# A change to a kernel

A Trainium2 kernel in raw Bass. Each change is traced through the code before it is run; then its result is given, and at the end why.

## The inputs

From the reference program:

~~~python
D_MODEL = 1024
BATCH = 1
SEQ = 1024
DEPTH = 2
CTX_LEN = 256
GRID_W = 64
NORM_EPS = 1e-6
MLSTM_WIDTH = 512
MLSTM_HEADS = 4
MLSTM_HEAD_DIM = MLSTM_WIDTH // MLSTM_HEADS
MLSTM_CHUNK = 64
RWKV_WIDTH = 512
RWKV_HEAD_DIM = 64
RWKV_HEADS = RWKV_WIDTH // RWKV_HEAD_DIM
RWKV_DECAY_LORA = 64
RWKV_ICLR_LORA = 64
RWKV_LN_EPS = 64e-5
HGRN_WIDTH = 512
HGRN_HEADS = 4
HGRN_CHUNK = 32
HYENA_WIDTH = 512
HYENA_BANDS = 16
HYENA_POS_DIM = 1 + 2 * HYENA_BANDS
HYENA_FILTER_HIDDEN = 64
HYENA_SIN_FREQ = 1.0
HYENA_FAST_DECAY = 0.3
HYENA_SLOW_DECAY = 1.5
HYENA_TARGET = 1e-2
HYENA_MOD_SHIFT = 0.05
EVEN_SPLITS = (MLSTM_WIDTH,) * 5 + (4 * MLSTM_HEADS,) + (RWKV_WIDTH,) * 4 + (2 * RWKV_DECAY_LORA, 2 * RWKV_ICLR_LORA)
EVEN_IN = sum(EVEN_SPLITS)
ODD_SPLITS = (HGRN_WIDTH,) * 5 + (HYENA_WIDTH,) * 4
ODD_IN = sum(ODD_SPLITS)
MIX_WIDTH_EVEN = MLSTM_WIDTH + RWKV_WIDTH
MIX_WIDTH_ODD = HGRN_WIDTH + HYENA_WIDTH
kernel_name = 'hybrid_mlstm_rwkv7_hgrn2_hyena_dit'
~~~

The reference program's inputs, by name, type and shape:

~~~text
x: float32 [1, 1024, 1024]
c: float32 [1, 1024]
ctx: float32 [1, 256, 1024]
c_ctx: float32 [1024]
l0_norm_g: float32 [1024]
l0_mod_w: float32 [1024, 3072]
l0_mod_b: float32 [3072]
l0_w_in: float32 [1024, 4880]
l0_w_out: float32 [1024, 1024]
l0_mlstm_conv_w: float32 [3, 1024]
l0_mlstm_gate_b: float32 [16]
l0_mlstm_norm_g: float32 [512]
l0_rwkv_mu: float32 [3, 512]
l0_rwkv_w0: float32 [2, 512]
l0_rwkv_w_up: float32 [2, 64, 512]
l0_rwkv_a0: float32 [2, 512]
l0_rwkv_a_up: float32 [2, 64, 512]
l0_rwkv_k_k: float32 [512]
l0_rwkv_k_a: float32 [512]
l0_rwkv_r_k: float32 [8, 64]
l0_rwkv_ln_w: float32 [512]
l0_rwkv_ln_b: float32 [512]
hgrn_lower_bounds: float32 [2, 512]
l1_norm_g: float32 [1024]
l1_mod_w: float32 [1024, 3072]
l1_mod_b: float32 [3072]
l1_w_in: float32 [1024, 4608]
l1_w_out: float32 [1024, 1024]
l1_hgrn_norm_g: float32 [512]
l1_hyena_short_w: float32 [3, 1536]
l1_hyena_short_b: float32 [1536]
l1_hyena_w1: float32 [33, 64]
l1_hyena_b1: float32 [64]
l1_hyena_w2: float32 [64, 64]
l1_hyena_b2: float32 [64]
l1_hyena_w3: float32 [64, 1024]
l1_hyena_bias: float32 [512]
final_norm_g: float32 [1024]
~~~

## The kernel

This version passes the check below. Parts that the changes do not touch are left out, as marked.

~~~python
from contextlib import ExitStack
import numpy as np
import concourse.bass as bass
from concourse import mybir
F32 = mybir.dt.float32
U32 = mybir.dt.uint32
ALU = mybir.AluOpType
ACT = mybir.ActivationFunctionType
AX = mybir.AxisListType
P = 128
D = 1024
KT = D // P
CTX, LAT = 256, 1024
TOK = CTX + LAT
TILES = TOK // P
CTX_TILES = CTX // P
W = 512
# ... lines 18 to 24 left out
R_HEADS, R_DIM, R_CHUNK = 8, 64, 64
# ... lines 26 to 29 left out
    at, where = 0, {}
# ... lines 31 to 97 left out
    def semaphore(self, name):
        self.in_use.append(self.nc.alloc_semaphore(name=f"{name}_{self.stages}"))
        self.free -= 1
        return self.in_use[-1]
# ... lines 102 to 104 left out
        at, width = CONSTS[name]
        return self.consts[0:rows, at:at + width]
    def param(self, name, i, rows=P):
        at = PARAMS[name][0] + i
        return self.params[0:rows, at:at + 1]
def stage_norm_and_project(p, x, hT, w_dram, raw, qT, kT, values, gate_rows, convolve, first_weight, weight, room, masks, taps, mix_k):
    nc = p.nc
    SLOTS, X_SLOTS, MOD_SLOTS = 2, 5, 4
    MOD, COLS, TURNED = 7, 0, 3
# ... lines 114 to 132 left out
    turned = p.semaphore("norm_turned")
# ... lines 134 to 165 left out
    with ExitStack() as local:
        sb = lambda name, shape: local.enter_context(nc.sbuf_tensor(name, shape, F32))
# ... lines 168 to 176 left out
        with nc.Block() as block:
# ... lines 178 to 281 left out
            def _(act):
# ... lines 283 to 296 left out
                def copy(u):
                    name, j, g = units[u]
                    at, width = GROUPS[g]
                    act.wait_ge(products_ready, u + 1)
                    src = p.psum[:, bank_of[u], 0:width]
                    if name == "v":
                        nc.scalar.copy(values[:, j], p.psum[:, bank_of[u], :].rearrange("p (h n) -> p h n", h=M_HEADS)).then_inc(copied, 1)
                    elif name == "gates":
                        nc.scalar.copy(gate_f[:, at:at + width], src[R_DIM:R_DIM + GATE_ROWS, :])
                        nc.scalar.copy(gate_i[:, at:at + width], src[0:GATE_ROWS, :]).then_inc(copied, 1)
                    else:
                        if name == "k" and g == 0:
                            act.wait_ge(finished, j + 1)
                        nc.scalar.copy(raw[:, j, at:at + width], src).then_inc(copied, 1)
# ... lines 311 to 423 left out
def conv3(nc, then, dst, src, taps):
    before, here, after = taps
# ... lines 426 to 439 left out
        last = p.nc.tensor.transpose(p.psum[:, bank, h * P:(h + 1) * P], y[:, t, h * P:(h + 1) * P], p.const("ident"))
    return last
def turned_chunks(p, y, t, bank):
    part = lambda q: slice(R_DIM * q, R_DIM * q + R_DIM)
    for c in range(2):
        for j in range(WT):
            to = slice(j * P + c * R_CHUNK, j * P + (c + 1) * R_CHUNK)
# ... lines 447 to 450 left out
def stage_turn_back(p, y, tiles, scale, shift, factor, mix, first, offset=0, turn=turned_tile):
    nc = p.nc
    p.begin_stage()
    turned = p.semaphore("back_turned")
# ... lines 455 to 457 left out
    with ExitStack() as local:
        mixT = local.enter_context(nc.sbuf_tensor(f"back_mixT{first}_{len(tiles)}", [P, WT, TOK], F32))
        with nc.Block() as block:
# ... lines 461 to 467 left out
            def _(act):
                for i, t in enumerate(tiles):
                    act.wait_ge(turned, i + 1)
# ... lines 471 to 489 left out
R_CHUNKS = TOK // R_CHUNK
R_PAIRS = R_HEADS // 2
R_LEVELS = 6
# ... lines 493 to 496 left out
def const_rwkv():
    C = R_CHUNK
    s, t = np.arange(C)[:, None], np.arange(C)[None]
    out = []
    for d in range(2):
        before = (s < t) if d == 0 else (s > t)
        upto = (s <= t) if d == 0 else (s >= t)
        cols = [before, upto, upto, before, before.T]
        for n in range(R_LEVELS):
            added = before & ((s >> (n + 1)) == (t >> (n + 1))) & ((s >> n) != (t >> n))
# ... lines 507 to 521 left out
def stage_mlstm(p, hT, w_in, qT, kT, v_aug, work, query_log, masks, cols, carry_wide, y, sums, taps, down, spill, weight, fill_room):
    nc = p.nc
    H, C, R = M_HEADS, M_CHUNK, GATE_ROWS
    BANKS, PIECES, GATE_BEATS, STEP_BEATS = 2, M_PIECES, 20, 6
# ... lines 526 to 536 left out
    steps = [(d, c) for pair in zip(scan_order(0, TILES, CTX_TILES), scan_order(1, TILES, CTX_TILES))
             for d, c in enumerate(pair)]
    N = len(steps)
# ... lines 540 to 544 left out
    SCORES, INSIDE, SHARED, FILL = 1, (2, 4), (4, 6), 6
    two = lambda banks: p.psum[:, banks[0]:banks[1], 0:2 * (P + 1)].rearrange("p b (h n) -> p b h n", h=2)
# ... lines 547 to 558 left out
    with ExitStack() as local:
        sb = lambda name, shape: local.enter_context(nc.sbuf_tensor("m_" + name, shape, F32))
# ... lines 561 to 579 left out
        with nc.Block() as block:
            @block.sync
            def _(sp):
# ... lines 583 to 587 left out
                def load_spread(i):
# ... lines 589 to 592 left out
                    sp.dma_start(spread(i), rows.unsqueeze(0).broadcast_to([P, H, C])).then_inc(spread_loaded[i % 2], 16)
# ... lines 594 to 602 left out
                sp.wait_ge(sig["turned"], 5)
# ... lines 604 to 611 left out
            def _(pe):
# ... lines 613 to 632 left out
                def turn_gates():
                    pe.wait_ge(sig["exps_ready"], 4)
                    for n, row in enumerate((key_log, query_scale, peak, key_scale)):
# ... lines 636 to 638 left out
                        last.then_inc(sig["turned"], 1)
# ... lines 640 to 642 left out
                    last.then_inc(sig["turned"], 1)
# ... lines 644 to 677 left out
                def update(i):
                    d, c = steps[i]
                    pe.wait_ge(sig["scaled"], i + 1)
                    for h in range(H):
                        last = nc.tensor.matmul(head_of(SHARED, h), keys[:, i % 2, h, :], v_aug[:, c, h, :], start=True, stop=True)
                    last.then_inc(sig["update_ready"], 1)
# ... lines 684 to 796 left out
            def _(dve):
# ... lines 798 to 833 left out
                def finish(i):
# ... lines 835 to 849 left out
                    inv = den[:, b, 2, :].unsqueeze(2).broadcast_to([P, H, P])
                    y_c = y[:, c, :].rearrange("p (h n) -> p h n", h=H)
                    if i not in second:
                        nc.vector.tensor_tensor(y_c, num[:, b, :, 0:P], inv, ALU.mult).then_inc(sig["y_ready"], 1)
# ... lines 854 to 883 left out
                before, at_end, whole = small[:, 0, :], small[:, 1, :], small[:, 2, :]
# ... lines 885 to 899 left out
                nc.vector.tensor_tensor(carry[:, :], whole, before, ALU.add).then_inc(sig["logs_ready"], 1)
                shift(1)
                shifted_to[0] = 2
                for n in range(4):
                    dve.wait_ge(sig["turned"], n + 1)
                    nc.vector.tensor_copy(cols[:, n], p.psum[:, n, 0:TILES * R].rearrange("p (c r) -> p c r", r=R)).then_inc(sig["columns_copied"], 1)
                dve.wait_ge(sig["turned"], 5)
# ... lines 907 to 929 left out
        sb = lambda name, shape: local.enter_context(nc.sbuf_tensor(name, shape, F32))
# ... lines 931 to 949 left out
    for q, at in ((0, R_CHUNK), (1, 0)):
# ... lines 951 to 965 left out
def stage_gate_and_prepare(p, hT, free, w_in, y, sums, mix, spill, bonus_dram, operands, down, up, mix_k, chunk_decay, weight, arena, vT,
# ... lines 967 to 971 left out
    PROJECT, TURN, RING, SMALL = 0, 2, 3, 7
# ... lines 973 to 1004 left out
    with ExitStack() as local:
        sb = lambda name, shape: local.enter_context(nc.sbuf_tensor(f"gp_{name}", shape, F32))
# ... lines 1007 to 1019 left out
        with nc.Block() as block:
# ... lines 1021 to 1054 left out
            def _(pe):
# ... lines 1056 to 1095 left out
                def spread_inverse(j):
# ... lines 1097 to 1099 left out
                    for g, (at, width) in enumerate(GROUPS):
                        bank = free_bank("spread", j, g)
# ... lines 1102 to 1110 left out
                def turn(t):
# ... lines 1112 to 1116 left out
                    last.then_inc(sig["turned"], 1)
# ... lines 1118 to 1142 left out
            def _(act):
# ... lines 1144 to 1173 left out
                def copy_inverse(j):
                    act.wait_ge(sig["inverse_turned"], j + 1)
                    nc.scalar.copy(inverse_rows[:, :], p.psum[0:2 * TILES, SMALL, 0:P]).then_inc(sig["inverse_copied"], 1)
# ... lines 1177 to 1182 left out
                def scale_turned(t):
                    act.wait_ge(sig["turned"], t + 1)
# ... lines 1185 to 1332 left out
def stage_rwkv_scan(p, arena, operands, v_dram, vT, own, chunk_decay, y, next_weights, free, bonus_dram):
    nc = p.nc
    C, J = R_CHUNK, R_PAIRS
    HALF = J * C
    TOP = R_LEVELS - 1
    steps = [(d, c) for d in range(2) for c in scan_order(d, R_CHUNKS, CTX // R_CHUNK)]
    N = len(steps)
    TURN_ROUND = N // 2
    direction = lambda b: steps[2 * b][0]
    B = N // 2
# ... lines 1343 to 1347 left out
    turned_masks_loaded = p.semaphore("r_turned_masks_loaded")
# ... lines 1349 to 1351 left out
    strict_ready = p.semaphore("r_strict_ready")
    products_read = p.semaphore("r_products_read")
    strict_read = p.semaphore("r_strict_read")
    level0_ready = p.semaphore("r_level0_ready")
    half_ready = p.semaphore("r_half_ready")
# ... lines 1357 to 1366 left out
    pulled_ready = p.semaphore("r_pulled_ready")
    pulled_copied = p.semaphore("r_pulled_copied")
    u_summed = p.semaphore("r_u_summed")
    u_copied = p.semaphore("r_u_copied")
    update_ready = p.semaphore("r_update_ready")
# ... lines 1372 to 1377 stand in the diff
    with ExitStack() as local:
        sb = lambda name, shape: local.enter_context(nc.sbuf_tensor(f"r_{name}", shape, F32))
        window = scan_window(arena)
        queries, keys = (lambda s: window[:, s % SLOTS, 0]), (lambda s: window[:, s % SLOTS, 1])
        prod = sb("prod", [P, 2, 2, 2, J, 2 * C])
        strict_t = sb("strict_t", [P, 2, 2, J, C])
        inv = sb("inv", [P, 2, 2, 2, J // 2, C])
        lower = sb("lower", [P, 2, J, C])
        half = sb("half", [P, 2, J, C])
        rest, pulled = sb("rest", [P, J, C]), sb("pulled", [P, 2, J, C])
# ... lines 1388 to 1396 stand in the diff
        bank = lambda b: p.psum[:, b, :]
        narrow = lambda a: a.rearrange("p (j n) -> p j n", n=C)
        paired = lambda a: a.rearrange("p (j n) -> p j n", n=P)
        at = lambda lane, j: slice((lane * J + j) * C, (lane * J + j + 1) * C)
        flat = lambda a: a.rearrange("p l j n -> p (l j) n")
        fours = [(lane, jj) for lane in range(2) for jj in range(J // 2)]
        quarters = [(0, 0), (1, 1), (0, 1), (1, 0)]
        four = lambda lane, jj: lane * (J // 2) + jj
        own_inverse = lambda b, lane, j, q: inv[part(q), b % 2, (j % 2) ^ q, lane, j // 2, :]
        pair_bank = lambda which, lane, jj: bank(PAIR + which)[:, four(lane, jj) * C:(four(lane, jj) + 1) * C]
        pair_banks = p.psum[:, PAIR:PAIR + 2, 0:HALF]
        with nc.Block() as block:
            @block.sync
            def _(sp):
                rate, last_queries, last_keys = prepared(free)
                for s, (d, c) in enumerate(steps):
                    if s >= SLOTS:
                        sp.wait_ge(outputs_ready, s - SLOTS + 1)
                    if s == TURN_ROUND:
# ... lines 1416 to 1420 left out
                    if s == R_EARLY + 1:
                        load_values(sp, vT, v_dram, R_EARLY_TOKENS, TOK, v_rest_loaded)
                        sp.dma_start(own[:, 1], p.dram["const_rwkv"][:, R_MASKS:2 * R_MASKS]).then_inc(turned_masks_loaded, 16)
# ... lines 1424 to 1427 left out
                    k = s - TURN_ROUND
# ... lines 1429 to 1438 left out
            def _(pe):
                def strict_products(b, lane):
                    s = 2 * b + lane
                    pe.wait_ge(operands_loaded[s % SLOTS], 16 * (s // SLOTS + 1))
                    if s:
                        pe.wait_ge(strict_read, s)
                    if lane == 0 and b >= 2:
                        pe.wait_ge(keys_copied, 2 * (b - 1))
                    for j, q in both:
                        last = nc.tensor.matmul(bank(STRICT)[part(q), at(lane, j)], queries(s)[part(q), j, q, :],
                                                keys(s)[part(q), j, q, :], start=True, stop=True)
                    last.then_inc(strict_ready, 1)
                def products(b, lane):
                    s = 2 * b + lane
                    if s:
                        pe.wait_ge(products_read, 2 * s)
                    if b:
                        pe.wait_ge(v_copied, 2 * (b - 1) + 1 + lane)
                    for j, q in both:
                        last = nc.tensor.matmul(bank(TURN + q)[:, j * P:(j + 1) * P], keys(s)[part(q), j, :, :],
                                                queries(s)[part(q), j, :, :], start=True, stop=True)
                    last.then_inc(products_ready, 1)
                def turn_keys(b):
                    for lane in range(2):
# ... lines 1463 to 1465 left out
                        if lane == 1:
                            pe.wait_ge(strict_read, min(2 * (b + 2), N))
                        for j in range(J):
                            last = nc.tensor.transpose(bank(KEYS[lane])[:, j * P:(j + 1) * P],
                                                       keys(s)[:, j].rearrange("p k t -> p (k t)"), p.const("ident"))
                        last.then_inc(keys_turned, 1)
                def turn_v(b, lane):
                    s, c = 2 * b + lane, steps[2 * b + lane][1]
                    if s == 0:
                        pe.wait_ge(v_loaded, 32)
                        pe.wait_ge(pads_cleared, 2)
                    if s == R_EARLY:
                        pe.wait_ge(v_rest_loaded, 32)
                    pe.wait_ge(products_read, min(4 * (b + 1) + 2 * lane, 2 * N))
                    if s:
                        pe.wait_ge(v_copied, s)
                    for j in range(J):
                        last = nc.tensor.transpose(bank(TURN + 1)[:, j * P:(j + 1) * P], vT[:, j, c * C:c * C + 2 * C], p.const("ident"))
                    last.then_inc(v_turned, 1)
                def pull(b):
                    pe.wait_ge(v_copied, 2 * (b + 1))
                    pe.wait_ge(state_ready, 2 * b + 1)
                    for lane in range(2):
                        for j, q in both:
                            last = nc.tensor.matmul(bank(CHAIN)[part(q), at(lane, j)], prod[part(1 - q), b % 2, lane, q, j, part(q)],
                                                    uv[part(1 - q), b % 2, lane, q, j, :], start=True, stop=True)
                    last.then_inc(pulled_ready, 1)
                def begin_chunk(b, lane):
# ... lines 1494 to 1496 left out
                    for j, q in both:
                        last = nc.tensor.matmul(bank(CHAIN)[part(q), at(0, j)], queries(s)[part(q), j, q, :], state[part(q), j, :],
                                                start=True, stop=True)
                    last.then_inc(rest_ready, 1)
                def solve_chunk(b, lane):
                    s = 2 * b + lane
                    pe.wait_ge(rest_copied, s + 1)
                    pe.wait_ge(upper_merged, TOP * (b + 1))
                    for j, q in both:
# ... lines 1506 to 1518 stand in the diff
                        last = nc.tensor.matmul(bank(CHAIN)[part(q), at(0, j)], k_tok[:, lane, j, part(q)],
                                                uv[:, b % 2, lane, q, j, :], start=True, stop=True)
                    last.then_inc(update_ready, 1)
                def end_outputs(b, lane):
                    for j, q in both:
                        last = nc.tensor.matmul(bank(OUT)[part(1 - q), at(0, j)], prod[:, b % 2, lane, q, j, part(1 - q)],
                                                uv[:, b % 2, lane, q, j, :], start=False, stop=(j == J - 1))
                    last.then_inc(outputs_ready, 1)
# ... lines 1527 to 1533 stand in the diff
                        for q, r in quarters:
                            last = nc.tensor.matmul(pair_bank(q, lane, jj)[part(r)], strict_t[part(q), b % 2, lane, 2 * jj + r, :],
                                                    own_inverse(b, lane, 2 * jj + r, q), start=True, stop=True)
                    last.then_inc(half_ready, 1)
                def upper_product(b, n):
                    pe.wait_ge(lower_turned, TOP * b + n)
                    pe.wait_ge(half_copied, TOP * b + n)
                    for lane, jj in fours:
                        for q, r in quarters:
                            last = nc.tensor.matmul(pair_bank(q ^ r, lane, jj)[part(q)], lower[part(r), q ^ r, four(lane, jj), :],
                                                    half[part(r), q, four(lane, jj), :], start=True, stop=True)
                    last.then_inc(upper_ready, 1)
# ... lines 1546 to 1593 stand in the diff
            def _(act):
                def copy_half(b, n):
                    act.wait_ge(half_ready, TOP * b + n)
                    if b or n > 1:
                        act.wait_ge(upper_ready, TOP * b + n - 1)
                    nc.scalar.copy(half[:, :, :, :].rearrange("p q f n -> p q (f n)"), pair_banks).then_inc(half_copied, 1)
                def copy_keys(b, lane):
                    act.wait_ge(keys_turned, 2 * b + lane + 1)
                    nc.scalar.copy(k_tok[:, lane], paired(bank(KEYS[lane]))).then_inc(keys_copied, 1)
                def copy_v(b, lane):
                    act.wait_ge(v_turned, 2 * b + lane + 1)
                    for q in range(2):
                        last = nc.scalar.copy(uv[part(1 - q), b % 2, lane, q], paired(bank(TURN + 1))[part(1 - q), :, part(q)])
                    last.then_inc(v_copied, 1)
                def copy_pulled(b):
                    act.wait_ge(pulled_ready, b + 1)
                    if b:
                        act.wait_ge(rest_copied, 2 * b)
                    nc.scalar.copy(flat(pulled[:, :, :, :]), narrow(bank(CHAIN))).then_inc(pulled_copied, 1)
                def copy_u(b, lane):
                    act.wait_ge(u_summed, 2 * b + lane + 1)
# ... lines 1615 to 1659 stand in the diff
                def then(instruction):
# ... lines 1661 to 1683 stand in the diff
                    nc.vector.transpose(lower[:, 0], here[:, 0])
                    for q in range(2):
                        last = nc.vector.transpose(lower[part(1 - q), 1], here[part(q), 1])
                    last.then_inc(lower_turned, 1)
                def merge_upper(b, n):
                    dve.wait_ge(upper_ready, TOP * b + n)
                    nc.vector.copy_predicated(inv[:, b % 2].rearrange("p s l j n -> p s (l j) n"), added_to_pairs(direction(b), n),
                                              pair_banks.rearrange("p r (f n) -> p r f n", n=C)).then_inc(upper_merged, 1)
                def add_rest(b, lane):
# ... lines 1693 to 1695 left out
                    if s:
                        dve.wait_ge(u_summed, s)
                    nc.vector.tensor_tensor(rest[:, :, :], pulled[:, lane], narrow(bank(CHAIN)[:, 0:HALF]), ALU.add).then_inc(rest_copied, 1)
                def update_state(b, lane):
                    s, (d, c) = 2 * b + lane, steps[2 * b + lane]
                    dve.wait_ge(update_ready, s + 1)
                    if s == TURN_ROUND - 1:
                        nc.vector.memset(state[:, :, :], 0.0).then_inc(state_ready, 1)
                        return
# ... lines 1705 to 1758 stand in the diff
    OUT, BONUS, BACK, NORM, MOD = 0, 4, 5, 6, 7
    SHIFT_SCALE, GATE_GROUPS, GATE_SLOTS, COLUMNS = 4, 2, 4, 6
    p.begin_stage()
    names = ("bonus_turned", "added", "centred", "squared", "sums", "roots", "head_normed", "turned_back", "shifted", "mixed",
             "products_ready", "gated", "summed", "squares_ready", "means_ready", "root_ready", "normed",
             "low_turned", "low_copied", "high_turned", "high_copied",
# ... lines 1765 to 1772 left out
    part = lambda q: slice(R_DIM * q, R_DIM * q + R_DIM)
# ... lines 1774 to 1776 left out
    wide = lambda a: a.unsqueeze(2).broadcast_to([P, H, R_DIM])
    gains = p.params[:, PARAMS["l1_norm_g"][0]:][:, 0:KT]
    mod_w = p.dram["l1_mod_w"].rearrange("(p k) n -> p k n", k=KT)
    with ExitStack() as local:
        sb = lambda name, shape: local.enter_context(nc.sbuf_tensor("fin_" + name, shape, F32))
# ... lines 1782 to 1789 left out
        def of_late(*shape):
            size = int(np.prod(shape))
# ... lines 1792 to 1803 left out
        with nc.Block() as block:
# ... lines 1805 to 1845 left out
            def _(pe):
                def turn_bonus(t):
                    pe.wait_ge(bonus_loaded[t % SLOTS], 16 * (t // SLOTS + 1))
                    if t:
                        pe.wait_ge(sig["added"], t)
                    for c in range(2):
                        for j in range(WT):
                            to = slice((c * WT + j) * R_DIM, (c * WT + j + 1) * R_DIM)
# ... lines 1854 to 2012 left out
            def _(dve):
# ... lines 2014 to 2018 left out
                def norm_heads(t):
                    yt = by_head(y[:, t, :])
                    dve.wait_ge(sig["bonus_turned"], t + 1)
                    nc.vector.tensor_tensor(y[:, t, :], y[:, t, :], p.psum[:, BONUS, :], ALU.add).then_inc(sig["added"], 1)
                    dve.wait_ge(sig["added"], t + 1)
# ... lines 2024 to 2138 left out
    at = tiles[0] * P
    with ExitStack() as local:
        sb = lambda name, shape: local.enter_context(nc.sbuf_tensor(f"out_{name}{layer}", shape, F32))
# ... lines 2142 to 2226 left out
G_LAT_CHUNKS = LAT // G_CHUNK
def const_hgrn():
    s, t = np.arange(P)[:, None], np.arange(P)[None]
    out = []
    for d in range(2):
        before = (s < t) if d == 0 else (s > t)
# ... lines 2233 to 2236 left out
def stage_hgrn(p, arena, hT, w_dram, mix, shared):
    nc = p.nc
    H, C, L = G_HEADS, G_CHUNK, G_LEVELS
    SLOTS, RING, BANKS, PIECES = TILES, 3, 3, G_PIECES
# ... lines 2241 to 2260 left out
    def plan(names_of_head, head, first, slots):
        total = due[max(due)]
        before = total
# ... lines 2264 to 2289 left out
    SCORES, KEYS, OUT, FILL = 0, 3, 4, 5
    free = arena[:, KT * TOK:]
    level = lambda w, n: free[:, ((L * w + n) % RING) * LAT:][:, 0:LAT]
    at = RING * LAT
# ... lines 2294 to 2307 left out
    with ExitStack() as local:
        sb = lambda name, shape: local.enter_context(nc.sbuf_tensor(f"g_{name}", shape, F32))
# ... lines 2310 to 2316 left out
        pairs = sb("pairs", [P, 2, G_LAT_CHUNKS, C])
# ... lines 2318 to 2325 left out
        with nc.Block() as block:
# ... lines 2327 to 2358 left out
            def _(pe):
                done = [0]
                def fill():
                    for f, (name, head, part, _) in enumerate(fills):
                        if f >= BANKS:
                            pe.wait_ge(sig["fill_copied"], f - BANKS + 1)
                        bank = p.psum[:, FILL + f % BANKS, :]
# ... lines 2366 to 2418 left out
                for s in range(LAST):
# ... lines 2420 to 2438 left out
                    if scan and c >= CTX_TILES:
                        lat, number = c - CTX_TILES, G_LAT_CHUNKS * u + i - CTX_TILES
                        if number:
                            pe.wait_ge(sig["y_copied"], number)
                        pe.wait_ge(sig["state_ready"], (SLOTS - 1) * u + i)
                        nc.tensor.matmul(out_bank, pairs[:, u % 2, lat, :], v[:, h % 2, c, :], start=True, stop=False)
                        nc.tensor.matmul(out_bank, q_decayed(u)[:, lat * C:(lat + 1) * C], state[:, u % 2, :],
                                         start=False, stop=True).then_inc(sig["outputs_ready"], 1)
# ... lines 2447 to 2450 left out
                    if scan and i < SLOTS - 1:
# ... lines 2452 to 2455 left out
                        if G_LAT_CHUNKS * u + max(i - CTX_TILES, 0):
                            pe.wait_ge(sig["y_copied"], G_LAT_CHUNKS * u + max(i - CTX_TILES, 0))
# ... lines 2458 to 2460 left out
            def _(act):
                def copy_fill(f):
                    name, head, part, _ = fills[f]
                    src = p.psum[:, FILL + f % BANKS, :]
                    if f == first_of[name, head] and head >= 2 and name != "turn":
# ... lines 2466 to 2471 left out
                        elif name == "v":
                            act.wait_ge(sig["outputs_ready"], G_LAT_CHUNKS * (old + 2))
# ... lines 2474 to 2481 left out
                    elif name == "v":
                        tiles = part[1] - part[0]
                        dst = v[:, head % 2, part[0]:part[1], :].rearrange("p t n -> p (t n)")
                        nc.scalar.copy(dst, src[:, 0:tiles * P]).then_inc(sig["fill_copied"], 1)
                    else:
# ... lines 2487 to 2491 left out
                        nc.scalar.copy(dst, src[:, 0:width]).then_inc(sig["fill_copied"], 1)
# ... lines 2493 to 2502 left out
                def take_exps(w, i):
# ... lines 2504 to 2512 left out
                    elif i == L + 1:
                        if w >= 2:
                            act.wait_ge(sig["outputs_ready"], G_LAT_CHUNKS * (w - 1))
                        nc.scalar.activation(q_decayed(w), decay[:, w % 2, CTX:TOK], ACT.Exp).then_inc(sig["exps_ready"], 1)
                def norm(h, step):
                    if step == 1:
                        act.wait_ge(sig["y_copied"], 2 * G_LAT_CHUNKS * (h + 1))
# ... lines 2520 to 2535 left out
                for s in range(LAST):
# ... lines 2537 to 2541 left out
                    if u >= 0 and i < SLOTS - 1:
# ... lines 2543 to 2546 left out
                        nc.scalar.copy(keys[:, i % 2, :], keys_bank).then_inc(sig["keys_copied"], 1)
# ... lines 2548 to 2560 left out
            def _(dve):
# ... lines 2562 to 2618 left out
                def merge(w, n, g):
                    m = group(w, n, g)
                    dve.wait_ge(sig["scores_ready"], m + 1)
                    if n == 0 and g == 0 and w >= 2:
                        dve.wait_ge(sig["outputs_ready"], G_LAT_CHUNKS * (w - 1))
# ... lines 2624 to 2627 left out
                def finish_chunk(u, i):
# ... lines 2629 to 2639 left out
                    if c >= CTX_TILES:
                        dve.wait_ge(sig["outputs_ready"], G_LAT_CHUNKS * u + i - CTX_TILES + 1)
                        out = y[:, h % 2, c - CTX_TILES, :]
                        if d == 0:
                            if h >= 2 and i == CTX_TILES:
                                dve.wait_ge(sig["fill_ready"], last_of["turn", h - 2])
                            nc.vector.tensor_copy(out, out_bank).then_inc(sig["y_copied"], 1)
                        else:
                            nc.vector.tensor_tensor(out, out, out_bank, ALU.add).then_inc(sig["y_copied"], 1)
# ... lines 2649 to 2731 left out
def conv_product(p, raw, uT, out, which):
    nc = p.nc
    dst = (uT, out, out)[which]
    def finish(then, j):
        n = which * WT + j
        before, here, after = (p.param("short_w", 3 * WT * tap + n) for tap in range(3))
# ... lines 2738 to 2740 left out
        last = nc.vector.scalar_tensor_tensor(o[:, 0:LAT - 1], r[:, 1:LAT], after, o[:, 0:LAT - 1], ALU.mult, ALU.add)
# ... lines 2742 to 2746 left out
def stage_hyena_inputs(p, hT, w_in, raw, uT, x0T, x1T, token_sums, hidden, w3, sums, differences, magnitudes, spare):
# ... lines 2748 to 2754 left out
    PAIRS, UNITS, PRODUCTS, EVICTIONS, BANKS, FILTER = 2 * WT, 4, 7, 7, 6, 6
    RELEASES = (None, 1, 2, 3, 5, 6, 7)
    HALF = KT // 2
# ... lines 2758 to 2760 left out
    column = lambda n: 5 * W + 2 * P * n
# ... lines 2762 to 2789 left out
    bank = lambda made: p.psum[:, made % BANKS, :]
    tokens = lambda half, g: hT[:, HALF * half:HALF * (half + 1), CTX + g * BANK:CTX + (g + 1) * BANK]
    with ExitStack() as local:
        sb = lambda name, shape: local.enter_context(nc.sbuf_tensor(f"yf_{name}", shape, F32))
# ... lines 2794 to 3027 left out
def stage_turn_u(p, uT, u_tok, matrix):
    nc = p.nc
    p.begin_stage()
    turned = p.semaphore("turn_turned")
# ... lines 3032 to 3050 left out
def stage_transforms(p, u_tok, sums, differences, magnitudes, uT, x0T, z, matrix, coefficients, work, spectra, mix, shared, spare):
    nc = p.nc
    HALF = W // 2
# ... lines 3054 to 3074 left out
    with ExitStack() as local:
        sb = lambda name, shape: local.enter_context(nc.sbuf_tensor(f"t_{name}", shape, F32))
        u_second, k_second = spare[:, 0:2 * BANK].rearrange("p (b n) -> p b n", b=2), spare[:, 2 * BANK:].rearrange("p (b n) -> p b n", b=4)
        norm = sb("norm", [P, 2, WT])
        with nc.Block() as block:
            @block.sync
            def _(sp):
# ... lines 3082 to 3090 left out
                for n, (_, column) in enumerate(G_AHEAD):
                    to = shared[:, n * KT * P:(n + 1) * KT * P].rearrange("p (k n) -> p k n", k=KT)
# ... lines 3093 to 3225 left out
        two = lambda a: a.rearrange("p (i k t) -> p i k t", i=2, k=KT // 2)
# ... lines 3227 to 3245 left out
def build_program(nc, dram, out):
    with ExitStack() as ctx:
# ... lines 3248 to 3253 left out
        with ExitStack() as second:
            shared = second.enter_context(nc.sbuf_tensor("second_shared", [P, G_PIECES * KT * P + 4 * TOK], F32))
# ... lines 3256 to 3318 left out
~~~

## The check

Each version is built for the chip and then run in the instruction-level simulator with its race detector on. The run must end, and the outputs must be finite and agree with the reference within bounds. A version can fail by a data race, a semaphore race, a deadlock, NaN or inf, wrong values, a read of memory that it has not written, or a refusal by the build. The simulator fills memory that was never written with NaN and refuses most reads of bytes that still belong to an earlier tile.

## Change 1, to the kernel above

~~~diff
--- before.py
+++ after.py
@@ -1372,6 +1372,7 @@
     state_ready = p.semaphore("r_state_ready")
     outputs_ready = p.semaphore("r_outputs_ready")
     y_copied = p.semaphore("r_y_copied")
+    y_added = p.semaphore("r_y_added")
     chain = p.semaphore("dve_chain")
     part = lambda q: slice(C * q, C * q + C)
     both = [(j, q) for j in range(J) for q in range(2)]
@@ -1388,9 +1389,9 @@
         k_tok = sb("k_tok", [P, 2, J, P])
         uv = sb("uv", [P, 2, 2, 2, J, C])
         state = sb("state", [P, J, C])
+        y_turned = sb("y_turned", [P, 2, J, C])
         product_mask = lambda d, q: own[:, d, 2 * C * q:2 * C * (q + 1)].unsqueeze(1).broadcast_to([P, J, 2 * C])
         column = lambda d, n: own[:, d, n * C:(n + 1) * C].unsqueeze(1)
-        strict = lambda d: column(d, 4).broadcast_to([P, J, C])
         added_to_pairs = lambda d, n: column(d, 5 + n).unsqueeze(1).bitcast(U32).broadcast_to([P, 2, J, C])
         identity = column(0, 5 + R_LEVELS).unsqueeze(1).broadcast_to([P, 2, J // 2, C])
         PAIR, KEYS, TURN, STRICT, CHAIN, OUT = 0, (2, 5), 3, 5, 6, 7
@@ -1506,13 +1507,15 @@
                         last = nc.tensor.matmul(bank(CHAIN)[part(q), at(1, j)], own_inverse(b, lane, j, q), rest[part(q), j, :],
                                                 start=True, stop=True)
                     last.then_inc(u_summed, 1)
-                def update(b, lane):
+                def begin_outputs(b, lane):
                     s = 2 * b + lane
                     if s:
                         pe.wait_ge(y_copied, s)
                     for j, q in both:
                         nc.tensor.matmul(bank(OUT)[part(1 - q), at(0, j)], queries(s)[part(q), j, 1 - q, :], state[part(q), j, :],
                                          start=(j == 0), stop=False)
+                def update(b, lane):
+                    s = 2 * b + lane
                     pe.wait_ge(keys_copied, s + 1)
                     pe.wait_ge(u_copied, s + 1)
                     for j, q in both:
@@ -1527,7 +1530,7 @@
                 def half_product(b, n):
                     if n == 1:
                         pe.wait_ge(strict_read, 2 * (b + 1))
-                        pe.wait_ge(level0_ready, 2 * (b + 1))
+                        pe.wait_ge(level0_ready, 4 * (b + 1))
                     if b or n > 1:
                         pe.wait_ge(upper_merged, TOP * b + n - 1)
                     for lane, jj in fours:
@@ -1546,48 +1549,52 @@
                 for lane in range(2):
                     strict_products(0, lane)
                     products(0, lane)
+                turn_v(0, 0)
                 for b in range(B):
+                    before, ahead = b > 0, b + 1 < B
                     half_product(b, 1)
-                    if b:
+                    if before:
                         begin_chunk(b - 1, 0)
-                    if b + 1 < B:
+                    if ahead:
                         strict_products(b + 1, 0)
                     upper_product(b, 1)
-                    if b:
+                    if before:
                         solve_chunk(b - 1, 0)
-                    turn_v(b, 0)
+                        begin_outputs(b - 1, 0)
                     half_product(b, 2)
-                    if b:
+                    if before:
                         update(b - 1, 0)
+                        end_outputs(b - 1, 0)
                     upper_product(b, 2)
-                    if b:
-                        end_outputs(b - 1, 0)
-                    if b + 1 < B:
+                    if ahead:
                         products(b + 1, 0)
                     half_product(b, 3)
-                    if b:
+                    if ahead:
+                        strict_products(b + 1, 1)
+                    if before:
                         begin_chunk(b - 1, 1)
-                    if b + 1 < B:
-                        strict_products(b + 1, 1)
                     upper_product(b, 3)
-                    if b:
+                    if before:
+                        begin_outputs(b - 1, 1)
                         solve_chunk(b - 1, 1)
+                    half_product(b, 4)
                     turn_v(b, 1)
-                    half_product(b, 4)
-                    if b:
+                    if before:
                         update(b - 1, 1)
+                        end_outputs(b - 1, 1)
                     upper_product(b, 4)
-                    if b:
-                        end_outputs(b - 1, 1)
-                    if b + 1 < B:
+                    if ahead:
                         products(b + 1, 1)
                     half_product(b, 5)
+                    pull(b)
+                    upper_product(b, 5)
                     turn_keys(b)
-                    upper_product(b, 5)
-                    pull(b)
+                    if ahead:
+                        turn_v(b + 1, 0)
                 for lane in range(2):
                     begin_chunk(B - 1, lane)
                     solve_chunk(B - 1, lane)
+                    begin_outputs(B - 1, lane)
                     update(B - 1, lane)
                     end_outputs(B - 1, lane)
             @block.scalar
@@ -1615,45 +1622,99 @@
                     for q in range(2):
                         last = nc.scalar.copy(uv[part(q), b % 2, lane, q], narrow(bank(CHAIN)[part(q), HALF:]))
                     last.then_inc(u_copied, 1)
+                def copy_strict(b, lane):
+                    s = 2 * b + lane
+                    act.wait_ge(strict_ready, s + 1)
+                    if b >= 2:
+                        act.wait_ge(half_ready, TOP * (b - 1))
+                    nc.scalar.copy(strict_t[:, b % 2, lane], narrow(bank(STRICT)[:, lane * HALF:(lane + 1) * HALF])).then_inc(strict_read, 1)
                 def copy_y(b, lane):
-                    if direction(b) == 0:
-                        act.wait_ge(outputs_ready, 2 * b + lane + 1)
-                        nc.scalar.copy(y[:, steps[2 * b + lane][1]], narrow(bank(OUT)[:, 0:HALF])).then_inc(y_copied, 1)
+                    s = 2 * b + lane
+                    act.wait_ge(outputs_ready, s + 1)
+                    turned = s - TURN_ROUND
+                    if turned >= 2:
+                        act.wait_ge(y_added, turned - 1)
+                    to = y[:, steps[s][1]] if turned < 0 else y_turned[:, s % 2]
+                    nc.scalar.copy(to, narrow(bank(OUT)[:, 0:HALF])).then_inc(y_copied, 1)
+                copy_strict(0, 0)
+                copy_strict(0, 1)
                 for b in range(B):
-                    for lane in range(2):
-                        copy_half(b, 1 + 2 * lane)
-                        if b:
-                            copy_u(b - 1, lane)
-                        copy_v(b, lane)
-                        copy_half(b, 2 + 2 * lane)
-                        if b:
-                            copy_y(b - 1, lane)
+                    before, ahead = b > 0, b + 1 < B
+                    if before:
+                        copy_keys(b - 1, 0)
+                        copy_keys(b - 1, 1)
+                    copy_half(b, 1)
+                    copy_v(b, 0)
+                    if b >= 2:
+                        copy_y(b - 2, 1)
+                    if before:
+                        copy_u(b - 1, 0)
+                    copy_half(b, 2)
+                    if ahead:
+                        copy_strict(b + 1, 0)
+                    copy_half(b, 3)
+                    if before:
+                        copy_y(b - 1, 0)
+                        copy_u(b - 1, 1)
+                    if ahead:
+                        copy_strict(b + 1, 1)
+                    copy_half(b, 4)
+                    copy_v(b, 1)
                     copy_half(b, 5)
-                    copy_keys(b, 0)
-                    copy_keys(b, 1)
                     copy_pulled(b)
+                copy_keys(B - 1, 0)
+                copy_keys(B - 1, 1)
+                copy_y(B - 2, 1)
                 for lane in range(2):
                     copy_u(B - 1, lane)
                     copy_y(B - 1, lane)
             @block.gpsimd
             def _(pool):
-                def begin_inverse(b, lane):
-                    pool.wait_ge(products_read, 2 * (2 * b + lane + 1))
-                    for q in range(2):
-                        pairs = prod[part(q), b % 2, lane, q, :, part(q)].rearrange("p (j r) n -> p r j n", r=2)
-                        last = nc.gpsimd.tensor_tensor(inv[part(q), b % 2, :, lane], pairs if q == 0 else pairs[:, ::-1],
-                                                       identity[part(q)], ALU.add)
-                    last.then_inc(level0_ready, 1)
+                begun, added = [0], [0]
+                def begin_inverse(b, lane, q):
+                    pool.wait_ge(products_read, 2 * (2 * b + lane) + q + 1)
+                    if added[0]:
+                        pool.wait_ge(y_added, added[0])
+                    if begun[0] >= 2:
+                        pool.wait_ge(level0_ready, begun[0] - 1)
+                    begun[0] += 1
+                    pairs = prod[part(q), b % 2, lane, q, :, part(q)].rearrange("p (j r) n -> p r j n", r=2)
+                    nc.gpsimd.tensor_tensor(inv[part(q), b % 2, :, lane], pairs if q == 0 else pairs[:, ::-1],
+                                            identity[part(q)], ALU.add).then_inc(level0_ready, 1)
+                def add_y(b, lane):
+                    s = 2 * b + lane
+                    if s >= TURN_ROUND:
+                        c = steps[s][1]
+                        pool.wait_ge(y_copied, s + 1)
+                        pool.wait_ge(level0_ready, begun[0])
+                        if added[0]:
+                            pool.wait_ge(y_added, added[0])
+                        added[0] += 1
+                        nc.gpsimd.tensor_tensor(y[:, c], y[:, c], y_turned[:, s % 2], ALU.add).then_inc(y_added, 1)
                 nc.gpsimd.memset(vT[part(0), :, 0:C], 0.0).then_inc(pads_cleared, 1)
                 pool.wait_ge(pads_cleared, 1)
                 nc.gpsimd.memset(vT[part(1), :, TOK:], 0.0).then_inc(pads_cleared, 1)
                 pool.wait_ge(pads_cleared, 2)
                 pool.wait_ge(masks_loaded, 16)
+                for lane in range(2):
+                    begin_inverse(0, lane, 0)
+                    begin_inverse(0, lane, 1)
                 for b in range(B):
-                    if b >= 2:
-                        pool.wait_ge(u_summed, 2 * (b - 1))
-                    for lane in range(2):
-                        begin_inverse(b, lane)
+                    before, ahead = b > 0, b + 1 < B
+                    if ahead:
+                        if before:
+                            pool.wait_ge(u_summed, 2 * b)
+                        begin_inverse(b + 1, 0, 0)
+                    if before:
+                        add_y(b - 1, 0)
+                    if ahead:
+                        begin_inverse(b + 1, 0, 1)
+                        begin_inverse(b + 1, 1, 0)
+                        begin_inverse(b + 1, 1, 1)
+                    if before:
+                        add_y(b - 1, 1)
+                add_y(B - 1, 0)
+                add_y(B - 1, 1)
             @block.vector
             def _(dve):
                 made = [0]
@@ -1661,23 +1722,15 @@
                     made[0] += 1
                     instruction.then_inc(chain, 1)
                     dve.wait_ge(chain, made[0])
-                def read_products(b, lane):
+                def read_products(b, lane, q):
                     s = 2 * b + lane
                     dve.wait_ge(products_ready, s + 1)
                     if b >= 2:
                         dve.wait_ge(outputs_ready, s - 3)
-                    for q in range(2):
-                        nc.vector.tensor_tensor(prod[:, b % 2, lane, q], paired(bank(TURN + q)), product_mask(direction(b), q), ALU.mult).then_inc(products_read, 1)
-                def read_strict(b, lane):
-                    s = 2 * b + lane
-                    dve.wait_ge(strict_ready, s + 1)
-                    if b >= 2:
-                        dve.wait_ge(half_ready, TOP * (b - 1))
-                    nc.vector.tensor_tensor(strict_t[:, b % 2, lane], narrow(bank(STRICT)[:, lane * HALF:(lane + 1) * HALF]),
-                                            strict(direction(b)), ALU.mult).then_inc(strict_read, 1)
+                    nc.vector.tensor_tensor(prod[:, b % 2, lane, q], paired(bank(TURN + q)), product_mask(direction(b), q), ALU.mult).then_inc(products_read, 1)
                 def turn_inverse(b, n):
                     if n == 1:
-                        dve.wait_ge(level0_ready, 2 * (b + 1))
+                        dve.wait_ge(level0_ready, 4 * (b + 1))
                     if b or n > 1:
                         dve.wait_ge(upper_merged, TOP * b + n - 1)
                     here = inv[:, b % 2].rearrange("p s l j n -> p s (l j) n")
@@ -1705,54 +1758,45 @@
                     then(nc.vector.tensor_tensor(state[:, :, :], state[:, :, :], narrow(bank(CHAIN)[:, 0:HALF]), ALU.add))
                     nc.vector.tensor_tensor(
                         state[:, :, :], state[:, :, :], chunk_decay[:, d, :, c].unsqueeze(2).broadcast_to([P, J, C]), ALU.mult).then_inc(state_ready, 1)
-                def add_y(b, lane):
-                    if direction(b) == 1:
-                        c = steps[2 * b + lane][1]
-                        dve.wait_ge(outputs_ready, 2 * b + lane + 1)
-                        nc.vector.tensor_tensor(y[:, c], y[:, c], narrow(bank(OUT)[:, 0:HALF]), ALU.add).then_inc(y_copied, 1)
                 nc.vector.memset(state[:, :, :], 0.0).then_inc(state_ready, 1)
                 dve.wait_ge(masks_loaded, 16)
                 for lane in range(2):
-                    read_strict(0, lane)
-                    read_products(0, lane)
+                    read_products(0, lane, 0)
+                    read_products(0, lane, 1)
                 turn_inverse(0, 1)
                 for b in range(B):
-                    if b:
+                    before, ahead = b > 0, b + 1 < B
+                    if b == 1:
+                        dve.wait_ge(turned_masks_loaded, 16)
+                    if before:
                         add_rest(b - 1, 0)
                     merge_upper(b, 1)
                     turn_inverse(b, 2)
-                    if b == 1:
-                        dve.wait_ge(turned_masks_loaded, 16)
-                    if b + 1 < B:
-                        read_strict(b + 1, 0)
-                    if b:
+                    if before:
                         update_state(b - 1, 0)
                     merge_upper(b, 2)
                     turn_inverse(b, 3)
-                    if b + 1 < B:
-                        read_products(b + 1, 0)
-                    if b:
-                        add_y(b - 1, 0)
+                    if ahead:
+                        read_products(b + 1, 0, 0)
+                    if before:
                         add_rest(b - 1, 1)
                     merge_upper(b, 3)
+                    if ahead:
+                        read_products(b + 1, 0, 1)
                     turn_inverse(b, 4)
-                    if b + 1 < B:
-                        read_strict(b + 1, 1)
-                    if b:
+                    if before:
                         update_state(b - 1, 1)
                     merge_upper(b, 4)
                     turn_inverse(b, 5)
-                    if b + 1 < B:
-                        read_products(b + 1, 1)
+                    if ahead:
+                        read_products(b + 1, 1, 0)
+                        read_products(b + 1, 1, 1)
                     merge_upper(b, 5)
-                    if b + 1 < B:
+                    if ahead:
                         turn_inverse(b + 1, 1)
-                    if b:
-                        add_y(b - 1, 1)
                 for lane in range(2):
                     add_rest(B - 1, lane)
                     update_state(B - 1, lane)
-                    add_y(B - 1, lane)
 def stage_finish(p, y_chunks, bonus_dram, factor_dram, mix, weights, late, gate_dram, x, x_out, stored, next_gate_dram, hT, weight):
     nc = p.nc
     H, SLOTS = R_HEADS, 3
~~~

### Trace

1. Hunks in order.
 - New semaphore `y_added`.
 - New SBUF tile `y_turned` [P,2,J,C], 2 KiB per partition; the `strict` mask goes.
 - `update` is split, giving `begin_outputs` (bank OUT=7).
 - `level0_ready` target goes from 2(b+1) to 4(b+1).
 - PE loop reordered: `turn_v(b+1,0)` at the end of trip b, `pull` before `turn_keys`.
 - ACT gains `copy_strict` (bank 5 to `strict_t`) and copies y in both directions.
 - Pool: `begin_inverse` per q, and a new `add_y`.
 - DVE: `read_products` per q; `read_strict` and `add_y` removed; the mask wait moves up.

2. Constants: TOK=1280, C=64, so 20 chunks, N=40, B=20, TURN_ROUND=20, TOP=5, J=4, HALF=256.

3. Does dropping the strict mask change values? `strict_t` now holds the full product. It is used in `half_product`, then `upper_product`, and `merge_upper` keeps only entries of `added`: s and t in one block of 2^(n+1) but different blocks of 2^n, ordered by `before`. Multiplying S on both sides by a block-diagonal inverse uses only S[a,b] with a in s's half-block and b in t's, so each such pair is already strictly ordered and the mask was 1 there. This needs the level-0 inverse to be zero outside 2-blocks. Const lines 507 to 521 are hidden, but stale entries would make the merged quadrant count S² twice even with the mask, so the passing kernel implies it. Infinities would already have become NaN under the old multiply by a zero mask. Values hold.

4. Bank 5 (STRICT and KEYS[1]). PE writes after `pe.wait_ge(strict_read, s)`, now raised by ACT after its read. `strict_products(b+1,0)` waits `keys_copied` 2b: `copy_keys(b-1,*)` opens ACT trip b, before `copy_half(b,1)`. `turn_keys(b)` lane 1 waits strict_read min(2(b+2),40): 4 at b=0, 40 at b=18 and b=19; `copy_strict(b+1,1)` precedes `copy_half(b,4)`. There is no circular wait. `strict_t[b%2]` reuse waits `half_ready` 5(b-1), all of round b-2.

5. Banks 3 and 4. `turn_v(b+1,0)` waits `products_read` min(4(b+2),80), both lanes of round b+1, which DVE reads before `merge_upper(b,5)`. `turn_v(b,1)` waits 4(b+1)+2, reached by `read_products(b+1,0,1)` after `merge_upper(b,3)`; PE issues `upper_product(b,3)` earlier. `products(b+1,0)` waits `v_copied` 2b+1, from `copy_v(b,0)` early in ACT trip b. The counts fit.

6. Does the earlier `turn_v` let `copy_v(b+1,0)` overwrite `uv[(b-1)%2]` too soon? Its last readers, update and `end_outputs(b-1,*)`, precede it on PE in trip b. The Trainium skill's TensorE page says matmuls complete in program order, so `v_turned` is raised after them. Closed.

7. `prod` reuse: `read_products(b+1,0,0)` waits outputs_ready 2b-1, raised in trip b by `end_outputs(b-1,0)`, which precedes `products(b+1,0)`. For lane 1 the value is 2b, before `products(b+1,1)`. Both targets are reachable.

8. Bank 7. `begin_outputs(s)` waits `y_copied` s. For s=2(b-1), `copy_y(b-2,1)` stands before `copy_u(b-1,0)` in ACT trip b, and its outputs came in PE trip b-1. For s=2b-1, `copy_y(b-1,0)` follows `copy_half(b,3)`, and PE has already issued that half product. At the tail, `copy_y(B-2,1)` supplies 38 for `begin_outputs(19,0)`. State is read before `update_ready`, so `update_state` cannot overwrite it. `start=(j == 0)` and the closing matmuls are unchanged, and nothing else writes bank 7 between them.

9. `k_tok`: `copy_keys(b,lane)` follows `keys_turned`, and `turn_keys(b)` follows `update(b-1,1)` on PE, so the old reader is done. `pull(b)` needs state_ready 2b+1, from `update_state(b-1,1)` before `merge_upper(b,4)`. This also closes.

10. Pool. `level0_ready` gets four increments per round; PE and DVE both use 4(b+1). `inv[(b+1)%2]` is reused after u_summed 2b, both chunks of round b-1, whose solve waited for all merges. `begin_inverse` waits products_read 4b+2·lane+q+1, matching DVE order. All of round b+1 is issued before `add_y(b-1,1)`, so the later `copy_y(b-1,1)` in ACT trip b+1 causes no loop. `add_y(b-1,0)` needs `copy_y(b-1,0)`, which needs only `add_y(b-2,0)` from the previous Pool trip.

11. `y_turned[s%2]`: `copy_y` waits `y_added` turned-1. For s=22 that is 1, the add of s=20; for s=39 it is 18, the add of s=37. The add waits y_copied s+1, so the slot is written first, and y[:,c] from the forward pass lies far below that count. Operands are SBUF float32, legal on Pool.

12. Semaphore order on Pool: the third `begin_inverse` waits level0_ready 1 with two possibly in flight. Could a later one raise it first? The GPSIMD page says each core takes instruction N+1 after its share of N, and completion needs all eight cores, so N completes first. The ordering stands. Waits with `added[0]` cover both directions between the two kinds of operation.

13. The moved wait `dve.wait_ge(turned_masks_loaded, 16)` now blocks DVE at the start of b=1, before `add_rest(0,0)`, when outputs_ready is 0. SP issues that load at s=R_EARLY+1 and, if s>=SLOTS, first waits outputs_ready s-SLOTS+1. A stall would need R_EARLY+1>=SLOTS. Before the change one output could already exist there. SLOTS must be at least 5, because `strict_products(b+1,0)` needs its load while outputs reach only 2b-2. R_EARLY is hidden; an early-values count below SLOTS-1 clears it, and no printed line contradicts that. It remains open.

14. Space: 2 KiB more and one more semaphore; neither total can be formed.

15. No printed line yields a fault. The riskiest new access is the Pool read-modify-write of y with `y_turned`, closed by `pool.wait_ge(y_copied, s + 1)` and `act.wait_ge(y_added, turned - 1)`. The residual risk is the earlier mask wait (a deadlock), then space. The expected result is a pass.

Verdict before the run: it passes the check (chance of passing: 73 in 100).

### Result

The version passed the check. It also gave the right result on a Trainium2 chip.

## Why change 1 passed

A near version failed with a data race:

~~~text
RaceCondition: Serialization hazard (Pool instruction with Q7 core 4 reading SBUF partitions 64-79 then Pool instruction with Q7 core 0 reading SBUF partitions 64-79): the earlier instruction is Pool instruction #142 and engine Pool is only synchronized with Pool instructions through #140 when the current instruction issues; two Q7 cores both reading, or both writing, the same 16 SBUF partitions at the same time can corrupt data and hang the Pool engine (seen on trn2 hardware). Make the Pool engine wait for the earlier instruction's completion before it issues the current one.
Earlier instruction:
[cut]
~~~

From that version to this one:

~~~diff
--- before.py
+++ after.py
@@ -1671,6 +1671,12 @@
             @block.gpsimd
             def _(pool):
+                begun, added = [0], [0]
                 def begin_inverse(b, lane, q):
                     pool.wait_ge(products_read, 2 * (2 * b + lane) + q + 1)
+                    if added[0]:
+                        pool.wait_ge(y_added, added[0])
+                    if begun[0] >= 2:
+                        pool.wait_ge(level0_ready, begun[0] - 1)
+                    begun[0] += 1
                     pairs = prod[part(q), b % 2, lane, q, :, part(q)].rearrange("p (j r) n -> p r j n", r=2)
                     nc.gpsimd.tensor_tensor(inv[part(q), b % 2, :, lane], pairs if q == 0 else pairs[:, ::-1],
@@ -1681,4 +1687,8 @@
                         c = steps[s][1]
                         pool.wait_ge(y_copied, s + 1)
+                        pool.wait_ge(level0_ready, begun[0])
+                        if added[0]:
+                            pool.wait_ge(y_added, added[0])
+                        added[0] += 1
                         nc.gpsimd.tensor_tensor(y[:, c], y[:, c], y_turned[:, s % 2], ALU.add).then_inc(y_added, 1)
                 nc.gpsimd.memset(vT[part(0), :, 0:C], 0.0).then_inc(pads_cleared, 1)
~~~

The most fragile place is the Pool queue, where `add_y` and `begin_inverse` now alternate. `add_y` works on all 128 partitions from start 0, so core 4 has 64-79. `begin_inverse` with q = 1 starts at partition 64, and cores are counted from the operand's start, so core 0 has 64-79. The near version let the two overlap.

Its message names core 4 then core 0 reading partitions 64-79, with Pool synchronized only through #140 while the earlier instruction is #142. The likely pair is `add_y(b - 1, 0)` followed by `begin_inverse(b + 1, 0, 1)`; the later instruction's id is cut.

The rule comes from the message: two cores must not both read, or both write, the same 16 partitions at once, and Pool must wait for the earlier completion. The GPSIMD page agrees that consecutive Pool instructions are no barrier between cores.

In this version `pool.wait_ge(y_added, added[0])` in `begin_inverse` closes that direction, and `pool.wait_ge(level0_ready, begun[0])` in `add_y` closes the reverse. Consecutive `begin_inverse` calls alternate q, so their partitions are disjoint; calls two apart use the same core map, and `begun[0] - 1` also orders them.

The trace in hindsight. Step 12 decided it, but only partly: it found the ordering between the two Pool operations without the reason for it, the differing core maps on partitions 64-127.

Step 12 is false in "Waits with `added[0]` cover both directions". That wait orders `add_y` before a later `begin_inverse`, or before the next `add_y`; from `begin_inverse` to `add_y` the order comes from `pool.wait_ge(level0_ready, begun[0])`.

Step 3 rested on left-out constants, step 13 on the unseen `R_EARLY` and `SLOTS`, and step 14 on totals that are not printed. The result settles that the values agree, that the mask wait does not stall and that the kernel fits.

To carry over. When a change mixes Pool instructions that start at different partitions on one queue, map each one's cores from its own start partition, and check for a completion wait in both directions wherever different cores touch the same 16 partitions.
